# A change to a kernel

A Trainium2 kernel in Tile. Each change is traced through the code before it is run; then its result is given, and at the end why.

## The inputs

From the reference program:

~~~python
D_MODEL = 1024
BATCH = 1
SEQ = 1024
DEPTH = 1
PLE_DIM = 256
NSA_HEADS = 8
NSA_GROUPS = 2
NSA_HPG = NSA_HEADS // NSA_GROUPS
HEAD_DIM = 64
CMP_LEN = 32
CMP_STRIDE = 16
CMP_HIDDEN = 256
SEL_LEN = 64
SEL_TOP = 16
WINDOW = 512
Q_BLOCK = 128
FORCE_SCORE = 1e4
CONV_CH = 512
CONV_WIDTH = 31
D_FF = 2816
FFN_CONV_WIDTH = 3
EPS = 1e-6
NEG = -1e30
NSA_Q = NSA_HEADS * HEAD_DIM
NSA_KV = 3 * 2 * NSA_GROUPS * HEAD_DIM
NSA_GATE = 3 * NSA_HEADS
CONV_IN = 2 * CONV_CH
MERGE = 2 * D_MODEL
N_IN = NSA_Q + NSA_KV + NSA_GATE + CONV_IN + MERGE
IN_SPLITS = (NSA_Q, NSA_Q + NSA_KV, NSA_Q + NSA_KV + NSA_GATE, NSA_Q + NSA_KV + NSA_GATE + CONV_IN)
kernel_name = "hybrid_nsa_conformer_convffn_ple"
_drawn_inputs = setup_inputs
def setup_inputs(seed: int = 0) -> dict:
    key = jax.random.key(seed)
    ks = jax.random.split(key, 32)
    f32 = jnp.float32
    def nrm(k, shape, fan_in):
        return jax.random.normal(k, shape, f32) * (fan_in ** -0.5)
    def gain(k, shape):
        return 1.0 + 0.05 * jax.random.normal(k, shape, f32)
    def small(k, shape):
        return 0.02 * jax.random.normal(k, shape, f32)
    L = DEPTH
    return {
        "x": jax.random.normal(ks[0], (BATCH, SEQ, D_MODEL), f32),
        "p": jax.random.normal(ks[1], (DEPTH, BATCH, SEQ, PLE_DIM), f32),
        "g_mix": gain(ks[2], (L, D_MODEL)),
        "w_in": nrm(ks[3], (L, D_MODEL, N_IN), D_MODEL),
        "cmp_pos_k": small(ks[4], (L, CMP_LEN, HEAD_DIM)),
        "cmp_pos_v": small(ks[5], (L, CMP_LEN, HEAD_DIM)),
        "w_cmp_k1": nrm(ks[6], (L, CMP_LEN * HEAD_DIM, CMP_HIDDEN), CMP_LEN * HEAD_DIM),
        "w_cmp_k2": nrm(ks[7], (L, CMP_HIDDEN, HEAD_DIM), CMP_HIDDEN),
        "w_cmp_v1": nrm(ks[8], (L, CMP_LEN * HEAD_DIM, CMP_HIDDEN), CMP_LEN * HEAD_DIM),
        "w_cmp_v2": nrm(ks[9], (L, CMP_HIDDEN, HEAD_DIM), CMP_HIDDEN),
        "w_o_nsa": nrm(ks[10], (L, NSA_Q, D_MODEL), NSA_Q),
        "conv_w": nrm(ks[11], (L, CONV_WIDTH, CONV_CH), CONV_WIDTH),
        "conv_b": small(ks[12], (L, CONV_CH)),
        "conv_ln_g": gain(ks[13], (L, CONV_CH)),
        "conv_ln_b": small(ks[14], (L, CONV_CH)),
        "w_conv_out": nrm(ks[15], (L, CONV_CH, D_MODEL), CONV_CH),
        "b_conv_out": small(ks[16], (L, D_MODEL)),
        "w_out": nrm(ks[17], (L, D_MODEL, D_MODEL), D_MODEL),
        "g_ffn": gain(ks[18], (L, D_MODEL)),
        "w_up": nrm(ks[19], (L, D_MODEL, 2 * D_FF), D_MODEL),
        "ffn_conv_w": nrm(ks[20], (L, FFN_CONV_WIDTH, 2 * D_FF), FFN_CONV_WIDTH),
        "ffn_conv_b": small(ks[21], (L, 2 * D_FF)),
        "w_down": nrm(ks[22], (L, D_FF, D_MODEL), D_FF),
        "g_ple": gain(ks[23], (L, D_MODEL)),
        "w_ple_gate": nrm(ks[24], (L, D_MODEL, D_MODEL), D_MODEL),
        "w_ple": nrm(ks[25], (L, PLE_DIM, D_MODEL), PLE_DIM),
        "g_final": gain(ks[26], (D_MODEL,)),
    }
def setup_inputs(seed=0):
    import zlib
    import numpy as np
    out = dict(_drawn_inputs(seed))
    spreads = {}
    factors = {'g_mix': 2.765,
     'cmp_pos_k': 23.535,
     'cmp_pos_v': 23.793,
     'conv_b': 4.653,
     'conv_ln_g': 2.965,
     'conv_ln_b': 8.0,
     'b_conv_out': 5.347,
     'ffn_conv_b': 3.941,
     'g_ple': 28.101}
    for name, (base, spread) in spreads.items():
        noise = np.random.default_rng([zlib.crc32(name.encode()), seed]).standard_normal(out[name].shape)
        drawn = base * np.exp(spread * noise) if base else spread * noise
        out[name] = __import__('jax').numpy.asarray(drawn.astype(out[name].dtype))
    for name, factor in factors.items():
        out[name] = (out[name] * factor).astype(out[name].dtype)
    return out
~~~

## The kernel

This version passes the check below. Parts that the changes do not touch are left out, as marked.

~~~python
from contextlib import ExitStack
import numpy as np
import concourse.bass as bass
import concourse.tile as tile
from concourse import mybir
from concourse._compat import with_exitstack
from concourse.masks import make_identity
F32 = mybir.dt.float32
F32R = mybir.dt.float32r
AF = mybir.ActivationFunctionType
ALU = mybir.AluOpType
AX = mybir.AxisListType
T = 1024
D = 1024
NF = 22
NEG = -1e30
EPS = 1e-6
C_CW = 0
C_CB = C_CW + 4 * 31
C_BO = C_CB + 4
C_FW = C_BO + 8
C_FB = C_FW + 44 * 3
C_PK = C_FB + 44
C_PV = C_PK + 16
C_GM = C_PV + 16
C_N = C_GM + 8
@with_exitstack
def tile_hybrid_block(ctx: ExitStack, tc: tile.TileContext, a: dict, out: bass.AP):
    nc = tc.nc
    PS = bass.MemoryType.PSUM
    const = ctx.enter_context(tc.tile_pool(name="const", bufs=1))
    small = ctx.enter_context(tc.tile_pool(name="small", bufs=4))
    wp = ctx.enter_context(tc.tile_pool(name="wp", bufs=2))
    dp = ctx.enter_context(tc.tile_pool(name="dp", bufs=1, space=bass.MemoryType.DRAM))
    cnt = [0]
    def nm(s):
        cnt[0] += 1
        return f"{s}{cnt[0]}"
    def pin(ins):
        return tc.keep_in_program_order(ins)
    class Pool:
        def __init__(self, name, bufs, **kw):
            self.stack = ExitStack()
            self.pool = self.stack.enter_context(tc.tile_pool(name=name, bufs=bufs, reuse_waits="tile", **kw))
        def __call__(self, shape, tag, dt=F32, **kw):
            return self.pool.tile(shape, dt, tag=tag, name=nm(tag), **kw)
        def close(self):
            self.stack.close()
    def weave(*lists):
        items = []
        for li, (l, lo, hi) in enumerate(lists):
            for j, f in enumerate(l):
                items.append((lo + (hi - lo) * (j + 0.5) / len(l), li, f))
        for _, _, f in sorted(items, key=lambda x: x[:2]):
            f()
    cv = const.tile([128, C_N], F32, name="cv")
    ident = const.tile([128, 128], F32, name="ident")
    make_identity(nc, ident)
    nhalf = const.tile([128, 32], F32, name="nhalf")[:, 0:1]
    nc.gpsimd.memset(nhalf, -0.5)
    order, pools = [], {"wp": wp}
    raws, made, raw_of, pair_of = [], [], {}, {}
    ahead = [2]
    lo_eng = [nc.vector]
    def w_fetch():
        while order and len(raws) < ahead[0]:
            key, src, n, pl, th, tl = order.pop(0)
            raw = wp.tile([128, n], F32, tag="wr", bufs=3, name=nm("wr"))
            nc.sync.dma_start(raw if len(src.shape) == 2 else raw.rearrange("p (c n) -> p c n", c=src.shape[1]), src)
            raws.append((key, raw, n, pl, th, tl))
    def w_split(after=None, before=None):
        w_fetch()
        if raws and raws[0][3] in pools:
            key, raw, n, pl, th, tl = raws.pop(0)
            hi = pools[pl].tile([128, n], F32R, tag=th, name=nm("wh"))
            lo = pools[pl].tile([128, n], F32R, tag=tl, name=nm("wl"))
            if before is not None:
                nc.gpsimd.tensor_copy(hi[:, 0:1], before)
            nc.scalar.activation(hi, raw, AF.Copy)
            if after is not None:
                nc.gpsimd.tensor_copy(lo.rearrange("p (c n) -> p c n", n=512)[:, :, 0], after.to_broadcast([128, n // 512]))
            for c0 in range(0, n, 512):
                cs = slice(c0, min(c0 + 512, n))
                lo_eng[0].tensor_tensor(lo[:, cs], raw[:, cs], hi[:, cs], op=ALU.subtract)
            raw_of[key] = raw
            made.append((key, (hi, lo)))
    def w_get(key):
        while not made:
            assert order or raws, key
            w_split()
        k, w = made.pop(0)
        assert k == key, (k, key)
        return w
    def add_w(key, src, n, pl="wp", th="wh", tl="wl"):
        order.append((key, src, n, pl, th, tl))
    def w_half(name, c):
        if c % 2 == 0:
            pair_of[name] = w_get((name, c // 2))
        return tuple(w[:, 512 * (c % 2):512 * (c % 2) + 512] for w in pair_of[name])
    def add_z(c):
        add_w(("z", c), a["w_z"][c], 1024)
    NDENSE, NFILL = 8, 6
    gate_chunks = list(range(16, 32))
# ... lines 104 to 108 left out
    for j, (k0, nk) in enumerate(((0, 3), (3, 3), (6, 2))):
        add_w(("v", j), a["w_v"][:, 280 * k0:280 * (k0 + nk)], 280 * nk, "qo", "q", "q")
    for c in [0, 1] + gate_chunks[NDENSE:NDENSE + NFILL] + [2, 3] + gate_chunks[NDENSE + NFILL:]:
        add_z(c)
    EARLY, NE = (3,), 4
    def add_pairs(name, src):
        for c in range(0, 8, 2):
            add_w((name, c // 2), src[c:c + 2].rearrange("c p n -> p c n"), 1024)
    add_pairs("co", a["w_co"])
    add_pairs("o", a["w_o"])
    def add_pw(js, *pool):
        held = None
        for j in js:
            if held != j // 2:
                add_w(("p", j // 2), a["p_t"][j // 2], 1024, *pool)
                held = j // 2
            add_w(("pl", j), a["w_pl"][j % 2], 1024, *pool)
    LATE = [j for j in range(4) if j not in EARLY]
    add_pw(LATE, "pp", "p", "p")
    add_w(("up", 0), a["w_up"][0], 1024, "wu")
    add_pw(EARLY)
    for j in range(1, NF):
        add_w(("up", j), a["w_up"][j], 1024)
    def split_psum(hi, lo, ps):
        nc.scalar.activation(hi, ps, AF.Copy)
        nc.vector.tensor_sub(lo, ps, hi)
    def mm(o, l, r, s, e):
        nc.tensor.matmul(o, l, r, start=s, stop=e, skip_group_check=True)
    def mm3(outs, wh, wl, movs, first, last):
        for j, (mh, ml) in enumerate(movs):
            mm(outs[j], wh, mh, first, False)
            mm(outs[j], wh, ml, False, False)
        for j, (mh, ml) in enumerate(movs):
            mm(outs[j], wl, mh, False, last)
    def rms_a(xt, gb, un):
        ss = small.tile([128, 1], F32, tag="ss", name=nm("ss"))
        nc.scalar.activation(un, xt, AF.Square, accum_out=ss)
        ms = small.tile([128, 1], F32, tag="ms", name=nm("ms"))
        nc.vector.tensor_scalar(ms, ss, 1.0 / D, EPS, op0=ALU.mult, op1=ALU.add)
        rs = small.tile([128, 1], F32, tag="rs", name=nm("rs"))
        nc.gpsimd.tensor_tensor(rs, ms, nhalf, op=ALU.pow)
        nc.vector.scalar_tensor_tensor(un, xt, rs, gb, op0=ALU.mult, op1=ALU.mult)
    psum = [Pool("ps1", 8, space=PS)]
    def tt_():
        return psum[0]([128, 512], "t")
    def tr4(src):
        pt = tt_().rearrange("p (k t) -> p k t", k=4)
        for k in range(4):
            nc.tensor.transpose(pt[:, k], src[:, 128 * k:128 * k + 128], ident)
        return pt
    def tr_split(src, dst, i):
        c0 = (i % 4) * 128
        pt = tr4(src)
        for kk in range(2):
            hi, lo = dst[kk]
            split_psum(hi[:, :, c0:c0 + 128], lo[:, :, c0:c0 + 128], pt[:, 2 * kk:2 * kk + 2])
    def bcast_row(pl, tag, idx, **kw):
        g = pl([128, D], tag, **kw)
        nc.scalar.dma_start(g, a["gains"][idx:idx + 1, :].partition_broadcast(128))
        return g
    def half_tiles(pl, tag, n):
        return [(pl([128, 2, 512], tag, F32R), pl([128, 2, 512], tag, F32R)) for _ in range(n)]
    gt_d = dp.tile([16, 128, T], F32, name="gt_d")
    bp_d = dp.tile([8, 128, T], F32, name="bp_d")
    pw_d = dp.tile([8, 128, D], F32, name="pw_d")
    kv_d = dp.tile([6, 128, T], F32, name="kv_d")
    y_d = dp.tile([8, 128, 512], F32, name="y_d")
    h_d = dp.tile([8, 128, D], F32, name="h_d")
    a_d = dp.tile([8, NF // 2, 128, 512], F32, name="a_d")
    o_d = dp.tile([4, 128, T], F32, name="o_d")
    ac = Pool("ac", 1, side="right")
    cw2 = ac([128, 172], "cw2")[:, 0:124]
    qo = Pool("qo", 6, side="right")
    pools["qo"] = qo.pool
    up_ = Pool("up", 16, side="right")
    kv = Pool("kv", 2)
    l2 = Pool("l2", 13)
    def s2(shape, dt=F32):
        return l2(shape, "s", dt)
    u = [half_tiles(up_, "u", 4) for _ in range(2)]
    xs = {}
    sq = s2([128, D])
    def a_load(i):
        xs[i] = s2([128, D])
        nc.sync.dma_start(xs[i], a["x"][i * 128:(i + 1) * 128, :])
    def a_norm(i):
        ss = small.tile([128, 1], F32, tag="ss", name=nm("ss"))
        nc.scalar.activation(sq, xs[i], AF.Square, accum_out=ss)
        ms = small.tile([128, 1], F32, tag="ms", name=nm("ms"))
        nc.vector.tensor_scalar(ms, ss, 1.0 / D, EPS, op0=ALU.mult, op1=ALU.add)
        rs = small.tile([128, 1], F32, tag="rs", name=nm("rs"))
        nc.gpsimd.tensor_tensor(rs, ms, nhalf, op=ALU.pow)
        for n in range(2 if i < 4 else 1):
            cs = slice(512 * n, 512 * n + 512) if i < 4 else slice(0, D)
            nc.vector.tensor_scalar(xs[i][:, cs], xs[i][:, cs], rs, None, op0=ALU.mult)
        return rs
    def a_tr(i, pt, k):
        c0 = 128 * (i % 4)
        nc.tensor.transpose(pt[:, c0:c0 + 128], xs[i][:, 128 * k:128 * k + 128], ident)
    def a_out(th, pt, k):
        hi, lo = u[th][k // 2]
        g = cv[:, C_GM + k:C_GM + k + 1]
        nc.scalar.activation(hi[:, k % 2], pt, AF.Copy, scale=g)
        nc.vector.scalar_tensor_tensor(lo[:, k % 2], pt, g, hi[:, k % 2], op0=ALU.mult, op1=ALU.subtract)
    def zsteps(z, w, th, nk=8, src=None, split=1):
        wh, wl = w
        srcs = src or u
        def step(k):
            sl = slice(128 * k, 128 * k + 128)
            movs = []
            for h in th:
                hi, lo = srcs[h][k // 2]
                movs.append((hi[:, k % 2], lo[:, k % 2]))
            mm3([z[h] for h in th], wh[:, sl], wl[:, sl], movs, k == 0, k == nk - 1)
            if k == split:
                w_split()
# ... lines 225 to 227 left out
    def drain(n):
        for _ in range(n):
            if bg:
                bg.pop(0)()
    def run(steps, rate=0.0):
        for f in steps:
            f()
            owed[0] += rate
            drain(int(owed[0]))
            owed[0] -= int(owed[0])
    def zchunk(c):
        w = w_get(("z", c))
        z = [tt_(), tt_()]
        return z, zsteps(z, w, (0, 1))
    HS = [slice(0, 512), slice(512, 1024)]
    acc = []
    TAPS = 0.9
    def glu_gate(zg):
        tg = s2([128, T])
        for h in range(2):
            nc.scalar.activation(tg[:, HS[h]], zg[h], AF.Tanh, scale=0.5)
        return tg
# ... lines 250 to 258 left out
        def tap(s):
            nc.vector.scalar_tensor_tensor(ac[:, s:], c[:, :T - s], cw2[:, w0 + 30 - s:w0 + 31 - s],
                                           ac[:, s:], op0=ALU.mult, op1=ALU.add)
# ... lines 262 to 285 left out
    def a_late(k):
        pts.append(tt_())
        for i in range(4):
            a_tr(i, pts[k], k)
# ... lines 290 to 294 left out
    def a2_tr(i, k):
        if k not in pt2:
            pt2[k] = tt_()
        a_tr(i, pt2[k], k)
# ... lines 299 to 303 left out
        aa.append(lambda i=i: rs8.update({i: a_norm(i)}))
# ... lines 305 to 316 left out
    ahead[0] = 3
# ... lines 318 to 344 left out
    def cmp_w(which):
        cmp["w", which] = [s2([128, 4, 256]) for _ in range(4)]
        for q4 in range(4):
            nc.sync.dma_start(cmp["w", which][q4], a["w_cmp1"][which, q4])
    def cmp_h(which):
# ... lines 350 to 360 left out
        hb = small.tile([128, 2], F32, tag="hb", name=nm("hb"))
# ... lines 362 to 366 left out
        nc.scalar.activation(x2, x1, AF.Square, scale=0.044715 ** 0.5)
# ... lines 368 to 394 left out
    def cmp_z(which):
        z, st = zchunk(4 + which)
        run(st, TAPS)
        cmp_w(which)
        cmp_e(which, z)
    cmp_z(0)
    def gate_end(c, z, t):
        for h in range(2):
            nc.scalar.activation(t[:, HS[h]], z[h], AF.Tanh, scale=0.5)
        nc.scalar.dma_start(gt_d[c - 16], t)
    side = {1: [lambda: cmp_h(0)], 3: [lambda: cmp_h(1), lambda: cmp_o(0)], 5: [lambda: cmp_o(1)]}
# ... lines 406 to 409 left out
        weave(([lambda f=f: run([f], TAPS) for f in st], 0, 1), (side.get(j, []), 0, 1))
# ... lines 411 to 414 left out
    def ln_a(i):
# ... lines 416 to 419 left out
        st = small.tile([128, 6], F32, tag="st", name=nm("st"))
        nc.vector.bn_stats(st, pt)
        mv = small.tile([128, 2], F32, tag="mv", name=nm("mv"))
        nc.vector.bn_aggr(mv, st)
        ms = small.tile([128, 1], F32, tag="ms", name=nm("ms"))
        nc.vector.tensor_scalar(ms, mv[:, 1:2], EPS, None, op0=ALU.add)
        rs = small.tile([128, 1], F32, tag="rs", name=nm("rs"))
        nc.gpsimd.tensor_tensor(rs, ms, nhalf, op=ALU.pow)
# ... lines 428 to 435 left out
    KS, KW, V = {}, {}, {}
# ... lines 437 to 442 left out
    for br in range(2):
# ... lines 444 to 447 left out
        for th in range(2):
            for g in range(2):
                src = z[th][64 * g:64 * g + 64]
                off = 64 if br == 0 and g == 0 else 0
                KK = KS[g] if br == 0 else KW[g]
# ... lines 453 to 461 left out
        hi, lo = w_get(("v", j))
# ... lines 463 to 485 left out
    weave(([lambda i=i: v_tile(i) for i in range(8)], 0, 1), ([lambda i=i: ln_a(i) for i in range(6)], 0, 1))
# ... lines 487 to 489 left out
    Q = [[None] * 4 for _ in range(2)]
    def q_end(c, z):
        for th in range(2):
            q = qo([128, 2, 512], "q", F32R)
            Q[th][c] = q
            for hh in range(2):
                src = z[th][64 * hh:64 * hh + 64]
                nc.scalar.activation(q[0:64, hh], src, AF.Copy)
                nc.scalar.activation(q[64:128, hh], src, AF.Copy)
                nc.vector.tensor_sub(q[64:128, hh], src, q[64:128, hh])
    z, st = zchunk(0)
    weave((st, 0, 1), ([lambda i=i: ln_a(i) for i in (6, 7)], 0, 1))
# ... lines 502 to 521 left out
    at = Pool("at", 6)
    O = [[None] * 4 for _ in range(2)]
    obank, cbank = {}, {}
    LAG = 3
    pend = []
    def later(f):
        pend.append(f)
        while len(pend) > LAG:
            pend.pop(0)()
    def segments(n):
        m = -(-n // 512)
        res, s = [], 0
        for j in range(m):
            e = n if j == m - 1 else (n * (j + 1) // m) // 2 * 2
            res.append((s, e))
            s = e
        return res
# ... lines 539 to 552 left out
    def qk_steps(un):
        i, g = un.i, un.g
        KK = KS[g] if un.br == 1 else KW[g]
        th, t0 = i // 4, 128 * (i % 4)
        def step(h, si):
            if h == 0 and si == 0:
                un.mx = as_([128, 2, 8], "mx")
                if un.br == 1:
                    un.S = at([128, 2, T], "S1", bufs=2)
                    if un.hp == 0:
                        cbank[i] = (at([128, 4, 64], "cs", bufs=2), as_([128, 4], "cmx"))
                else:
                    un.S = at([128, 2, 640], "S2", bufs=2)
            S = un.S[:, h]
            q = Q[th][2 * g + un.hp][:, h, t0:t0 + 128]
            s, e = un.segs[si]
            ps = tt_()
            mm(ps[:, 0:e - s], q, KK[0][:, un.k0 + s:un.k0 + e], True, False)
            mm(ps[:, 0:e - s], q, KK[1][:, un.k0 + s:un.k0 + e], False, True)
            o = 0
            if un.nc and si == 0:
                o = un.nc
                C, cmx = cbank[i]
                hd = 2 * un.hp + h
                nc.vector.tensor_tensor_reduce(out=C[:, hd], in0=ps[:, 0:64], in1=cm[:, i], scale=0.125,
                                               scalar=-3e38, op0=ALU.add, op1=ALU.max,
                                               accum_out=cmx[:, hd:hd + 1])
            n = e - s - o
            d = slice(s + o - un.nc, e - un.nc)
            mxo = un.mx[:, h, si:si + 1]
            mask = None
            if si == un.nseg - 1:
                mask = dm[:, 512 - n:512]
            elif un.br == 2 and i >= 4 and si == 0:
                mask = em[:, 0:n]
            if mask is not None:
                nc.vector.tensor_tensor_reduce(out=S[:, d], in0=ps[:, o:e - s], in1=mask, scale=0.125,
                                               scalar=-3e38, op0=ALU.add, op1=ALU.max, accum_out=mxo)
            else:
                nc.vector.tensor_scalar(S[:, d], ps[:, o:e - s], 0.125, -3e38, op0=ALU.mult, op1=ALU.max,
                                        accum_out=mxo)
        return [(lambda h=h, si=si: step(h, si)) for h in range(2) for si in range(un.nseg)]
    NAHEAD = 2
    def norm(un, b):
        d = un.S[:, :, 256 * b:min(256 * b + 256, 128 * un.nb)]
        nc.gpsimd.tensor_tensor(d, d, un.r.unsqueeze(2).to_broadcast([128, 2, d.shape[2]]), op=ALU.mult)
# ... lines 599 to 602 left out
        def s_max():
            un.ngm = as_([128, 2], "ngm")
            nc.vector.tensor_reduce(un.ngm, un.mx[:, :, 0:un.nseg], axis=AX.X, op=ALU.max, negate=True)
            un.sm = as_([128, 2], "sm")
            un.r = as_([128, 2], "r")
        def s_exp(h):
            nc.scalar.activation(un.S[:, h, 0:nk], un.S[:, h, 0:nk], AF.Exp, bias=un.ngm[:, h:h + 1],
                                 accum_out=un.sm[:, h:h + 1])
        def s_r():
            nc.vector.reciprocal(un.r, un.sm)
            nc.vector.tensor_mul(un.r, un.r, gts[:, i, gi:gi + 2])
        def c_sub():
            C, cmx = cbank[i]
            nc.gpsimd.tensor_tensor(C, C, cmx.unsqueeze(2).to_broadcast([128, 4, 64]), op=ALU.subtract)
            nc.scalar.activation(C, C, AF.Exp)
        def c_norm():
            C, cmx = cbank[i]
            csm, rc = as_([128, 4], "csm"), as_([128, 4], "rc")
            nc.vector.tensor_reduce(csm, C, axis=AX.X, op=ALU.add)
            nc.vector.reciprocal(rc, csm)
            nc.vector.tensor_mul(rc, rc, gts[:, i, g * 4:g * 4 + 4])
            nc.gpsimd.tensor_tensor(C, C, rc.unsqueeze(2).to_broadcast([128, 4, 64]), op=ALU.mult)
# ... lines 625 to 630 left out
    def av_steps(un):
# ... lines 632 to 635 left out
        def bstep(b):
# ... lines 637 to 645 left out
            P = at([128, 2, 512], "P", F32R, bufs=4)
            split_psum(P[:, 0, 0:n], P[:, 1, 0:n], pt[:, 0:n])
            def f():
                if i not in obank:
                    obank[i] = tt_()
                    first = True
                else:
                    first = False
                ob = obank[i][:, 256 * hp:256 * hp + 256]
                for x, blk in enumerate(blks):
                    sb = un.k0 // 128 + blk
                    v = V[g][sb // 4][:, sb % 4, un.br - 1]
                    end = last and b == npair - 1 and x == len(blks) - 1
                    mm(ob, v, P[:, 0, 256 * x:256 * x + 256], first and x == 0, False)
                    mm(ob, v, P[:, 1, 256 * x:256 * x + 256], False, end)
                if last and b == npair - 1:
                    fin(i, g)
            later(f)
        def cstep():
            C, _ = cbank.pop(i)
# ... lines 666 to 669 left out
            P = at([128, 2, 512], "P", F32R, bufs=4)
            split_psum(P[:, 0, 0:256], P[:, 1, 0:256], pt[:, 0:256])
            def f():
                ob = obank[i].rearrange("p (a b t) -> p a b t", a=2, b=2)
                for par in range(2):
                    mm(ob[:, :, par], vcz[:, par, g], P[:, 0, 0:256], False, False)
                    mm(ob[:, :, par], vcz[:, par, g], P[:, 1, 0:256], False, False)
# ... lines 677 to 685 left out
        lo = at([128, 2, 128], "olo", bufs=1)
# ... lines 687 to 699 left out
    WA, WB, WC = 0.5, 3, 0.1
    QK, SM = 3, 2
# ... lines 702 to 730 left out
        def step(k, half):
            if k == 0 and half == 0:
                st["w"] = w_get(("z", c))
                st["z"] = [tt_(), tt_()]
            z, (wh, wl) = st["z"], st["w"]
            sl = slice(128 * k, 128 * k + 128)
            for h in range(2):
                hi, lo = u[h][k // 2]
                if half == 0:
                    mm(z[h], wh[:, sl], hi[:, k % 2], k == 0, False)
                    mm(z[h], wh[:, sl], lo[:, k % 2], False, False)
                else:
                    mm(z[h], wl[:, sl], hi[:, k % 2], False, k == 7)
            if half == 1 and k == 1:
                w_split()
            if half == 1 and k == 7:
                end(c, z)
        return [((0.85, 0.43)[half], lambda k=k, half=half: step(k, half)) for k in range(8) for half in range(2)]
    def gate_fill(c):
        return chunk_fill(c, lambda c, z: gate_end(c, z, at([128, T], "t", bufs=3)))
    def kv_back(g):
        KS[g] = [kv([128, 1088], "ks", F32R) for _ in range(2)]
        KW[g] = [kv([128, T], "kw", F32R) for _ in range(2)]
        for p in range(2):
            nc.gpsimd.tensor_copy(KS[g][p][:, 0:64], kcs[:, g, p])
            nc.gpsimd.dma_start(KS[g][p][:, 64:1088], kv_d[p])
            nc.gpsimd.dma_start(KW[g][p], kv_d[2 + p])
# ... lines 758 to 774 left out
    def swap():
        up_.close()
        hold["o0"] = Pool("o0", 4, side="right")
        hold["cx"] = Pool("cx", 12, side="right")
        for q in (2, 3):
            ln_b0(q, hold["cx"]([128, 2, 512], "p"))
    def o_back():
        for th in range(2):
            for pr in range(2):
                O[th][pr] = hold["o0"]([128, 2, 512], "o", F32R)
                nc.gpsimd.dma_start(O[th][pr].rearrange("p a t -> p (a t)"), o_d[2 * th + pr])
    def ln_b0(q, t=None):
        t = t or at([128, 2, 512], "t", bufs=3)
        for r in range(2):
            hold["y", 2 * q + r] = t[:, r]
            nc.sync.dma_start(t[:, r], y_d[2 * q + r])
    def ln_b1(i):
        if i % 4 == 0:
            c2[i // 4] = half_tiles(hold["cx"], "p", 2)
        tr_split(hold.pop(("y", i)), c2[i // 4], i)
        if i == 5:
            w_split()
    def yb_fill(c):
        st = {}
        def step(k):
            if k == 0:
                st["t"] = at([128, T], "t", bufs=3)
                nc.sync.dma_start(st["t"], gt_d[8 + c])
                w = w_half("co", c)
                st["z"] = [tt_(), tt_()]
                st["s"] = zsteps(st["z"], w, (0, 1), nk=4, src=c2, split=0 if c % 2 == 0 else -1)
            st["s"].pop(0)()
            if k == 3:
                t, ys = st["t"], at([128, T], "t", bufs=3)
                for h in range(2):
                    nc.scalar.activation(ys[:, HS[h]], st["z"][h], AF.Identity, bias=cv[:, C_BO + c:C_BO + c + 1],
                                         scale=0.5)
                    nc.vector.scalar_tensor_tensor(t[:, HS[h]], t[:, HS[h]], 1.0, ys[:, HS[h]],
                                                   op0=ALU.add, op1=ALU.mult)
                nc.sync.dma_start(bp_d[c], t)
        return [(1.3, lambda k=k: step(k)) for k in range(4)]
    def pw_steps(j, tag):
        th, n = divmod(j, 2)
        def step(i):
            if i == 0:
                if hold.get("pk") != (th, tag):
                    hold["pk"] = (th, tag)
                    hold["p"] = w_get(("p", th))
                hold["w"] = w_get(("pl", j))
                w_split()
            (ph, pl), (wh, wl) = hold["p"], hold["w"]
            ps = tt_()
            for k in range(2):
                hs = slice(512 * k + 128 * i, 512 * k + 128 * i + 128)
                mm(ps, ph[:, hs], wh[:, HS[k]], k == 0, False)
                mm(ps, ph[:, hs], wl[:, HS[k]], False, False)
                mm(ps, pl[:, hs], wh[:, HS[k]], False, k == 1)
            o = f2()
            nc.scalar.activation(o, ps, AF.Copy)
            nc.sync.dma_start(pw_d[4 * th + i, :, HS[n]], o)
        return [lambda i=i: step(i) for i in range(4)]
# ... lines 836 to 855 left out
    SEQO = [(op, k) for op in (1, 2, 6, 5, 3, 7, 4) for k in range(4)]
    def s_(k):
        return me([128, 512], "e") if k < 3 else mq[0]([128, 512], "e", bufs=2)
    def x_(m):
        if m >= 26:
            return [me([128, 512], "e", F32R) for _ in range(2)]
        pl, n = (me, 4) if m % 3 < 2 else (mq[0], 3)
        return [pl([128, 512], "x", F32R, bufs=n) for _ in range(2)]
    def w_tile(tag, dt=F32R):
        t = wp.tile([128, 1024], dt, tag=tag, name=nm(tag))
        return t[:, HS[0]], t[:, HS[1]]
    def o_load(q):
        n, k = divmod(q, 4)
        W[n][k] = mw([128, 1024], "w")
        nc.sync.dma_start(W[n][k], a["w_ot"][n, k])
    def blocks(k):
        (a11, a21), (a12, a22) = ([M[2 * k + j][:, HS[h]] for h in range(2)] for j in range(2))
        (b11, b21), (b12, b22) = ([None if W[n][k] is None else W[n][k][:, HS[h]] for h in range(2)] for n in range(2))
        return a11, a21, a12, a22, b11, b21, b12, b22
    def o_s(k):
        a11, a21, _, a22 = blocks(k)[:4]
        s1o[k], s2o[k] = s_(k), s_(k)
        nc.vector.tensor_tensor(s1o[k], a21, a22, op=ALU.add)
        nc.vector.tensor_tensor(s2o[k], s1o[k], a11, op=ALU.subtract)
    def o_t(k):
        b11, _, b12, b22 = blocks(k)[4:]
        t2o[k] = mq[0]([128, 512], "t2", bufs=4)
        nc.vector.tensor_tensor(b11, b12, b11, op=ALU.subtract)
        nc.vector.tensor_tensor(t2o[k], b22, b11, op=ALU.subtract)
        nc.vector.tensor_tensor(b12, b22, b12, op=ALU.subtract)
    def o_prep(m):
# ... lines 887 to 890 left out
        V = nc.vector
        if op == 3:
            V.tensor_tensor(s2o[k], a12, s2o[k], op=ALU.subtract)
        elif op == 7:
            V.tensor_tensor(a21, a11, a21, op=ALU.subtract)
        elif op == 4:
            V.tensor_tensor(b21, b21, t2o[k], op=ALU.subtract)
        x, b = {1: (a11, b11), 2: (a12, b21), 6: (s2o.get(k), t2o.get(k)), 5: (s1o.get(k), b11), 3: (s2o.get(k), b22),
                7: (a21, b12), 4: (a22, b21)}[op]
        if op == 4:
            b2 = mp([128, T], "m", F32R)
            pair_o.append((b2[:, HS[0]], b2[:, HS[1]]))
        elif m % 2 == 0:
            pair_o.extend(zip(w_tile("wh"), w_tile("wl")))
        bh, bl = pair_o.pop(0)
        ah, al = x_(m)
        nc.scalar.activation(bh, b, AF.Copy)
# ... lines 908 to 911 left out
    def ya_steps(z, w, th, split=0):
        wh, wl = w
        def step(k):
            sl = slice(128 * k, 128 * k + 128)
            mm3([z[h] for h in th], wh[:, sl], wl[:, sl], [(O[h][k][:, 0], O[h][k][:, 1]) for h in th],
                k == 0, k == 3)
            if k == split:
                w_split()
        return [(lambda k=k: step(k)) for k in range(4)]
    cx = hold["cx"]
    for c in range(8):
# ... lines 923 to 928 left out
        for th in range(2):
            hs = HS[th]
            nc.vector.scalar_tensor_tensor(M[c][:, hs], ta[:, hs], 1.0, z[th], op0=ALU.add, op1=ALU.mult)
        nc.gpsimd.dma_start(M[c], bp_d[c], accum_op=ALU.add)
        if c in (3, 5, 7):
            o_s((c - 3) // 2)
    cx.close()
    mq.append(Pool("mq", 9))
    hold["o0"].close()
    qo.close()
    ac.close()
    pad = Pool("pad", 1, side="right")
    nc.gpsimd.memset(pad([128, 248], "pad")[:, 0:1], 0.0)
    fp = Pool("fp", 10, side="right")
    pp = Pool("pp", 4, side="right")
    pools["pp"] = pp.pool
    def f4():
        return fp([128, T], "f")
    def f2():
        return fp([128, 512], "s", bufs=5)
    H = [None] * 8
    gffn = f4()
    nc.scalar.dma_start(gffn, a["gains"][1:2, :].partition_broadcast(128))
    ob = {}
    def o_mm(ms, i):
        for m in ms:
            op, k = SEQO[m]
            name, first, r, n = SUMS[op]
            if op in (1, 2) and k == 0:
                ob[name, i] = tt_()
            z = ob[name, i]
            ah, al, bh, bl = ops_o[m]
            ts_ = slice(128 * i, 128 * i + 128)
            mm(z, ah[:, ts_], bh, first and k == 0, False)
            mm(z, ah[:, ts_], bl, False, False)
            mm(z, al[:, ts_], bh, False, k == 3)
            if k == 3:
                hh = H[4 * r + i][:, HS[n]]
                nc.vector.scalar_tensor_tensor(hh, z, 0.5, hh, op0=ALU.mult, op1=ALU.add)
    SUMS = {1: ("A", True, 0, 0), 2: ("E", True, 0, 0), 6: ("A", False, 0, 1), 5: ("E", True, 1, 1),
            3: ("E", False, 0, 1), 7: ("A", False, 1, 1), 4: ("A", False, 1, 0)}
    def pair(pl):
        return pl([128, 4, 512], "T", F32R), pl([128, 4, 512], "T", F32R)
    TO = {}
    nun = {}
    def norm_a(i):
        nun[i] = f4()
        rms_a(H[i], gffn, nun[i])
        nc.sync.dma_start(h_d[i], H[i])
    def put(op, i, src):
        c0 = 128 * (i % 4)
        hi, lo = TO[op]
        hi, lo = hi[:, :, c0:c0 + 128], lo[:, :, c0:c0 + 128]
        src = src.rearrange("p (k t) -> p k t", k=4) if len(src.shape) == 2 else src
        nc.scalar.activation(hi, src, AF.Copy)
        nc.vector.tensor_tensor(lo, src, hi, op=ALU.subtract)
    def put_dma(op, i, src):
        c0 = 128 * (i % 4)
        hi, lo = TO[op]
        hi, lo = hi[:, :, c0:c0 + 128], lo[:, :, c0:c0 + 128]
        nc.scalar.activation(hi, src, AF.Copy)
        nc.scalar.activation(lo, hi, AF.Copy, scale=-1.0)
        nc.gpsimd.dma_start(lo, src, accum_op=ALU.add)
    def norm_b(i, b):
        put(1 + b, i, tr4(nun[i][:, HS[b]]))
    def norm_c(i):
        c0 = 128 * (i % 4)
        cs = slice(c0, c0 + 128)
        p1 = tt_().rearrange("p (k t) -> p k t", k=4)
        for k in range(4):
            nc.tensor.matmul(p1[:, k], nun[i][:, 128 * k:128 * k + 128], ident, start=k == 0, stop=k == 3,
                             is_transpose=True, skip_group_check=True)
        p2 = tr4(nun[i][:, HS[1]])
        def f3():
            return gA([128, 4, 128], "S", bufs=10)
        t3 = f3()
        nc.scalar.activation(t3, p1, AF.Copy)
        for part in TO[1]:
            mm(p1, nid, part[:, :, cs], False, part is TO[1][1])
        t1 = f3()
        nc.scalar.activation(t1, p1, AF.Copy)
        put(5, i, p1)
        t2 = f3()
        nc.vector.tensor_tensor(t2, p2, t1, op=ALU.subtract)
        put(6, i, t2)
        nc.vector.tensor_tensor(t3, p2, t3, op=ALU.subtract)
        put(7, i, t3)
        put(3, i, p2)
        p4 = tt_().rearrange("p (k t) -> p k t", k=4)
        for part in TO[2]:
            mm(p4, pid, part[:, :, cs], part is TO[2][0], part is TO[2][1])
        t4 = f3()
        nc.vector.tensor_tensor(t4, p4, t2, op=ALU.subtract)
        put_dma(4, i, t4)
    def o_steps(lo, hi):
        def step(m):
            op, k = SEQO[m]
            o_prep(m + 2)
            if m < 4 or 8 <= m < 12:
                i = m if m < 4 else m - 4
                H[i] = f4()
                nc.scalar.activation(H[i][:, 0:1], ops_o[m][0].bitcast(F32)[:, 0:1], AF.Copy)
                nc.gpsimd.dma_start(H[i], a["x"][128 * i:128 * i + 128, :])
            if 3 <= m < 7:
                o_t(m - 3)
            if op == 4:
                if k == 0:
                    pools["wu"] = wp
                if k == 2:
                    w_split()
                if k == 3:
                    for i in range(4):
                        o_mm([m - 3, m - 2, m - 1, m], i)
                        if i < 3:
                            norm_a(4 + i)
            elif k == 3:
                for i in range(4):
                    o_mm([m - 1, m], i)
            elif k < 2:
                for i in range(4):
                    o_mm([m], i)
        return [lambda m=m: step(m) for m in range(lo, hi)]
    for m in range(2):
        o_prep(m)
    o_s(3)
    weave((o_steps(0, 20), 0, 1), ([f for j in LATE for f in pw_steps(j, 0)], 0, 0.7))
    pp.close()
    gA4 = Pool("gA4", 4, side="right")
    for op in (1, 2):
        TO[op] = pair(gA4)
    weave((o_steps(20, 28), 0, 1),
          ([f for i in range(4) for f in (lambda i=i: norm_a(i), lambda i=i: norm_b(i, 0), lambda i=i: norm_b(i, 1))],
           0, 0.8))
    mq[0].close()
    me.close()
    mw.close()
    mp.close()
    gB = Pool("gB", 10)
    gA = Pool("gA", 1)
    pn = gA([128, 512], "pn", F32R)
    pid, nid = pn[:, 0:128], pn[:, 128:256]
    nc.scalar.activation(pid, ident, AF.Copy)
    nc.scalar.activation(nid, ident, AF.Copy, scale=-1.0)
    for op in (6, 5, 7, 3, 4):
        TO[op] = pair(gB)
    ORDER = (1, 2, 6, 5, 7, 3, 4)
    WS, vraw, graw, sums = {}, {}, {}, {}
    zg, zv, bank = {}, {}, {}
    def v_load(j):
        if j < NE:
            graw[j] = f4()
            nc.sync.dma_start(graw[j], a["w_up"][j])
        vraw[j] = f4()
        nc.sync.dma_start(vraw[j], a["w_up"][NF + j])
    def gen(j, op):
        if op == 1:
            WS[j, 0] = w_get(("up", j))
        if op <= 2:
            WS[j, op] = tuple(w[:, HS[op - 1]] for w in WS[j, 0])
            return
        g, v = graw.get(j, raw_of["up", j]), vraw[j]
        a11, a12, a21, a22 = g[:, HS[0]], g[:, HS[1]], v[:, HS[0]], v[:, HS[1]]
        if op == 4:
            src = a22
        else:
            src = f2() if op != 5 else None
            if op == 6:
                s1 = f2()
                sums[j] = (s1, src)
                nc.vector.tensor_tensor(s1, a21, a22, op=ALU.add)
                nc.vector.tensor_tensor(src, s1, a11, op=ALU.subtract)
            elif op == 5:
                src = sums[j][0]
            elif op == 7:
                nc.vector.tensor_tensor(src, a11, a21, op=ALU.subtract)
            elif op == 3:
                nc.vector.tensor_tensor(src, a12, sums[j][1], op=ALU.subtract)
        hi, lo = gA([128, 512], "S", F32R, bufs=10), gA([128, 512], "S", F32R, bufs=10)
        nc.scalar.activation(hi, src, AF.Copy)
        nc.vector.tensor_tensor(lo, src, hi, op=ALU.subtract)
        WS[j, op] = (hi, lo)
    def prod(j, op):
        nb, first, last = {1: ("A", True, True), 2: ("B", True, True), 6: ("A", False, True), 5: ("E", True, True),
                           7: ("A", False, True), 3: ("E", False, True), 4: ("A", False, True)}[op]
        if first:
            bank[j, nb] = tt_()
        z = bank[j, nb]
        wh, wl = WS.pop((j, op))
        th, tl = TO[op]
        for k in range(4):
            sl = slice(128 * k, 128 * k + 128)
            mm(z, wh[:, sl], th[:, k], first and k == 0, False)
            mm(z, wh[:, sl], tl[:, k], False, False)
            mm(z, wl[:, sl], th[:, k], False, k == 3)
        if op == 1:
            zg[j] = f4()
        if op == 5:
            zv[j] = f4()
        d = (zg if op in (1, 2, 6, 3) else zv)[j][:, HS[op not in (1, 2, 4)]]
        if op in (1, 6, 5, 4):
            nc.scalar.activation(d, z, AF.Copy)
        else:
            nc.vector.tensor_add(d, z, d)
        if op == 4:
            conv_g(j)
        if op == 5:
            conv_v(j - 1)
    def conv_g(j):
        o = conv3(j, zg[j])
        nc.scalar.activation(o, o, AF.Gelu_apprx_tanh)
        zg[j] = o
    def conv_v(j):
        if j >= 0:
            o = conv3(NF + j, zv[j])
            (nc.gpsimd if j < NF - 1 else nc.vector).tensor_tensor(o, zg[j], o, op=ALU.mult)
            spill(j, o, nc.scalar if j < NF - 1 else nc.gpsimd)
    even = {}
    def spill(j, o, q):
# ... lines 1147 to 1155 left out
        s1, s2, s4 = f2(), f2(), f2()
        nc.vector.tensor_tensor(s1, e1, o1, op=ALU.add)
        nc.vector.tensor_tensor(e1, e0, e1, op=ALU.subtract)
        nc.vector.tensor_tensor(s2, s1, e0, op=ALU.subtract)
# ... lines 1160 to 1162 left out
    def conv3(c, z):
        o = f4()
        wc = C_FW + 3 * c
        nc.scalar.activation(o, z, AF.Identity, bias=cv[:, C_FB + c:C_FB + c + 1], scale=cv[:, wc + 2:wc + 3])
        nc.vector.scalar_tensor_tensor(o[:, 1:], z[:, :T - 1], cv[:, wc + 1:wc + 2], o[:, 1:],
                                       op0=ALU.mult, op1=ALU.add)
        nc.vector.scalar_tensor_tensor(o[:, 2:], z[:, :T - 2], cv[:, wc:wc + 1], o[:, 2:],
                                       op0=ALU.mult, op1=ALU.add)
        return o
    PG = {m: q for q, m in enumerate([*range(30, 45, 2), *range(54, 69, 2)])}
    vp = []
    NK = NF // 2
    SEQ = [(op, k) for op in (1, 2, 6, 5, 3, 7, 4) for k in range(NK)]
    raw_a, raw_b, raw_c, ops_a, ops_b, t1, t2, t3 = ({} for _ in range(8))
    pair_b, wg, wgr = [], {}, {}
    def v_():
        return vp[0]([128, 512], "v")
    def load(src):
        r = gd([128, 512], "r", bufs=10)
        nc.sync.dma_start(r, src)
        return r
    def a_tile():
        return gd([128, 512], "a", F32R)
    def d_load(m):
        if m >= len(SEQ):
            return
        op, k = SEQ[m]
        raw_a[m] = load(a_d[op, k])
        be, bo = a["w_dn"][2 * k], a["w_dn"][2 * k + 1]
        if op == 1:
            raw_b[m] = load(be[:, HS[0]])
        elif op == 2:
            raw_b[m] = load(bo[:, HS[0]])
            raw_c[m] = load(be[:, HS[1]])
        elif op == 6:
            raw_b[m] = load(bo[:, HS[1]])
        elif op == 3:
            raw_b[m] = load(bo[:, HS[1]])
        elif op == 4:
            raw_b[m] = load(bo[:, HS[0]])
    def h_load(m):
# ... lines 1204 to 1208 left out
        if op in (1, 6, 5, 4) and 4 <= k < 8:
            _, _, r, n = SUMS[op]
            i = 4 * r + k - 4
            if op in (1, 5):
                H[i] = f4()
            if op == 1:
                nc.gpsimd.tensor_copy(H[i][:, 0:1], ops_a[m][0].bitcast(F32)[:, 0:1])
# ... lines 1216 to 1218 left out
    def d_keep(m):
        k = SEQ[m][1]
        t1[k] = v_()
        nc.scalar.activation(t1[k], raw_c.pop(m), AF.Copy)
    def d_prep(m):
        if m >= len(SEQ):
            return
        op, k = SEQ[m]
        if m % 2 == 0:
            pair_b.extend(zip(w_tile("wh"), w_tile("wl")))
        hi, lo = pair_b.pop(0)
        if op == 5:
            b = t1.pop(k)
        elif op == 7:
            b = t3.pop(k)
        else:
            b = raw_b.pop(m)
        if op == 2:
            c, t3[k] = raw_c.pop(m), v_()
            nc.vector.tensor_sub(t1[k], c, t1[k])
            nc.scalar.activation(t3[k], c, AF.Copy)
        elif op == 6:
            t2[k] = v_()
            nc.vector.tensor_sub(t2[k], b, t1[k])
            b = t2[k]
        elif op == 3:
            nc.vector.tensor_sub(t3[k], b, t3[k])
        elif op == 4:
            nc.vector.tensor_sub(b, b, t2.pop(k))
        nc.scalar.activation(hi, b, AF.Copy)
        nc.vector.tensor_tensor(lo, b, hi, op=ALU.subtract)
        ops_b[m] = (hi, lo)
        x = raw_a.pop(m)
        hi, lo = a_tile(), a_tile()
        nc.scalar.activation(hi, x, AF.Copy)
# ... lines 1254 to 1258 left out
                d_keep(m)
        if m - 1 in PG:
            q = PG[m - 1]
            r = wgr.pop(q)
            hi, lo = vp[0]([128, 512], "v", F32R), vp[0]([128, 512], "v", F32R)
            pin(nc.scalar.activation(hi, r, AF.Copy))
            pin(nc.vector.tensor_tensor(lo, r, hi, op=ALU.subtract))
            wg[q] = (hi, lo)
    bk = {}
    early = [[lambda j=j: (gen(j, 1), gen(j, 2), prod(j, 1)), lambda j=j: prod(j, 2)] for j in range(NE)]
    early.insert(1, [f for j in EARLY for f in pw_steps(j, 1)])
    early = [f for l in early for f in l]
    prep = [f for i in range(4, 8) for f in (lambda i=i: i == 7 and norm_a(i), lambda i=i: norm_c(i))]
    prep.insert(7, lambda: v_load(0))
    prep.insert(8, lambda: gen(0, 6))
    weave((early, 0, 1), (prep, 0, 0.5))
    for op in ORDER[3:]:
        gen(0, op)
    for j in range(NF):
        if j + 1 < NF:
            v_load(j + 1)
        for op in ORDER:
            more = j + 1 < NF and (op > 2 or j + 1 >= NE)
            if op > 2 or j >= NE:
                prod(j, op)
            if j == NF - 1 and op == 2:
                gA4.close()
                gd = Pool("gd", 8, side="right")
                for m in range(6):
                    d_load(m)
                for m in range(4):
                    d_prep(m)
            if more:
                gen(j + 1, op)
    gA.close()
    gB.close()
    def d_mm(ms, i):
        for m in ms:
            op, k = SEQ[m]
            name, first, r, n = SUMS[op]
# ... lines 1299 to 1310 left out
    def n_a(i):
        nun[i] = wp.tile([128, D], F32, tag="wr", bufs=3, name=nm("un"))
        rms_a(H[i], gple, nun[i])
    def n_b(i):
        un = nun.pop(i)
        nn[i] = [vp[0]([128, 4, 128], "v", F32R) for _ in range(4)]
        for b in range(2):
            split_psum(nn[i][b], nn[i][2 + b], tr4(un[:, HS[b]]))
    vp.append(Pool("vp", 50))
    for m in range(4):
        d_keep(m)
    gple = gfin = None
    for m, (op, k) in enumerate(SEQ):
        if m > 0:
# ... lines 1325 to 1329 left out
        if m == 4 * NK:
            gple, gfin = f4(), f4()
            for g, r in ((gple, 2), (gfin, 3)):
                pin(nc.sync.dma_start(g, a["gains"][r:r + 1, :].partition_broadcast(128)))
        if k < NK - 2:
            for i in range(4):
                d_mm([m], i)
        elif k == NK - 1:
            for i in range(4):
                d_mm([m - 1, m], i)
                if op == 4 and i < 3:
                    n_b(i) if i < 2 else None
                    n_a(i + 2) if i < 2 else None
        if op == 7 and k in (2, 6):
            n_a(k // 4)
    def gate_out(i):
# ... lines 1346 to 1353 left out
        ss = small.tile([128, 3], F32, tag="ss2", name=nm("ss"))
        fo = wp.tile([128, D], F32, tag="wh", name=nm("fo"))
        steps = []
        def prod(j, k):
            c0, c1 = pieces[j]
            zj = z[j][:, 0:c1 - c0]
            nh, nl = nq[k // 4][:, k % 4], nq[2 + k // 4][:, k % 4]
            wh, wl = (w[:, c0 % 512:(c1 - 1) % 512 + 1] for w in wg[8 * (c0 // 512) + k])
            mm(zj, nh, wh, k == 0, False)
            mm(zj, nh, wl, False, False)
            mm(zj, nl, wh, False, k == 7)
# ... lines 1365 to 1377 left out
        def end():
            m = len(pieces) - 1
            ms = small.tile([128, 1], F32, tag="ms", name=nm("ms"))
# ... lines 1381 to 1385 left out
            rs = small.tile([128, 1], F32, tag="rs", name=nm("rs"))
# ... lines 1387 to 1416 left out
    def kc(w):
        k, c = w.shape
        return w.reshape(k // 128, 128, c).transpose(1, 0, 2).reshape(128, -1)
# ... lines 1420 to 1437 left out
    def col(v):
        return v.reshape(-1, 128).T
# ... lines 1440 to 1449 left out
def kernel(**inputs):
# ... lines 1451 to 1455 left out
    for name, arr in arrays.items():
        feed[f"in_{name}_dram"] = arr
        aps[name] = nc.dram_tensor(f"in_{name}_dram", arr.shape, mybir.dt.from_np(arr.dtype),
                                   kind="ExternalInput").ap()
    o = nc.dram_tensor("out_0_dram", (T, D), F32, kind="ExternalOutput").ap()
# ... lines 1461 to 1465 left out
~~~

## The check

Each version is built for the chip and then run in the instruction-level simulator with its race detector on. The run must end, and the outputs must be finite and agree with the reference within bounds. A version can fail by a data race, a semaphore race, a deadlock, NaN or inf, wrong values, a read of memory that it has not written, or a refusal by the build. The simulator fills memory that was never written with NaN and refuses most reads of bytes that still belong to an earlier tile. Tile gives a tile its slot at its first write; tiles of one tag take their slots in the order in which the code first writes them, while other ready work may be reordered; a deadlock over slots is found when the kernel is built. The race detector takes semaphore waits and drains, with what follows from them, as order. Queue order serves between TensorE's matmuls and transposes, except in the row-tile case below; on another engine it does not order a compute instruction's write after an earlier compute instruction's read, whatever the distance. It also counts as data races, when nothing orders them, two engines on one PSUM bank and 32-partition quadrant, reads included; two matmuls from different row tiles of one tiling mode into one bank and quadrant; and two Pool instructions in which different Q7 cores both read or both write the same 16 partitions, the cores being counted from each operand's start partition. A wait on an engine's compute instruction covers its earlier compute instructions. Most reads of SBUF or PSUM bytes last written under another tensor's name are refused, padding included.

## Change 1, to the kernel above

~~~diff
--- before.py
+++ after.py
@@ -940,6 +940,7 @@
     pad = Pool("pad", 1, side="right")
     nc.gpsimd.memset(pad([128, 248], "pad")[:, 0:1], 0.0)
     fp = Pool("fp", 10, side="right")
+    gA4 = [Pool("gA4", 2, side="right")]
     pp = Pool("pp", 4, side="right")
     pools["pp"] = pp.pool
     def f4():
@@ -969,11 +970,24 @@
             3: ("E", False, 0, 1), 7: ("A", False, 1, 1), 4: ("A", False, 1, 0)}
     def pair(pl):
         return pl([128, 4, 512], "T", F32R), pl([128, 4, 512], "T", F32R)
-    TO = {}
+    TO = {1: pair(gA4[0])}
     nun = {}
-    def norm_a(i):
-        nun[i] = f4()
-        rms_a(H[i], gffn, nun[i])
+    sq = {}
+    def norm_s(i, n):
+        if n == 0 or i not in nun:
+            nun[i] = nun.get(i) or f4()
+        ss = small.tile([128, 1], F32, tag="ss", name=nm("ss"))
+        nc.scalar.activation(nun[i][:, HS[n]], H[i][:, HS[n]], AF.Square, accum_out=ss)
+        ms = small.tile([128, 1], F32, tag="ms", name=nm("ms"))
+        nc.vector.tensor_scalar(ms, ss, 1.0 / D, sq.pop(i, EPS), op0=ALU.mult, op1=ALU.add)
+        sq[i] = ms
+    def norm_a(i, n=1):
+        norm_s(i, n)
+        rs = small.tile([128, 1], F32, tag="rs", name=nm("rs"))
+        nc.gpsimd.tensor_tensor(rs, sq[i], nhalf, op=ALU.pow)
+        for h in range(2):
+            nc.vector.scalar_tensor_tensor(nun[i][:, HS[h]], H[i][:, HS[h]], rs, gffn[:, HS[h]],
+                                           op0=ALU.mult, op1=ALU.mult)
         nc.sync.dma_start(h_d[i], H[i])
     def put(op, i, src):
         c0 = 128 * (i % 4)
@@ -1040,10 +1054,12 @@
                     for i in range(4):
                         o_mm([m - 3, m - 2, m - 1, m], i)
                         if i < 3:
-                            norm_a(4 + i)
+                            norm_a(4 + i, 0)
             elif k == 3:
                 for i in range(4):
                     o_mm([m - 1, m], i)
+                    if op == 7:
+                        norm_s(4 + i, 1)
             elif k < 2:
                 for i in range(4):
                     o_mm([m], i)
@@ -1053,9 +1069,8 @@
     o_s(3)
     weave((o_steps(0, 20), 0, 1), ([f for j in LATE for f in pw_steps(j, 0)], 0, 0.7))
     pp.close()
-    gA4 = Pool("gA4", 4, side="right")
-    for op in (1, 2):
-        TO[op] = pair(gA4)
+    gA4.append(Pool("gA5", 2, side="right"))
+    TO[2] = pair(gA4[1])
     weave((o_steps(20, 28), 0, 1),
           ([f for i in range(4) for f in (lambda i=i: norm_a(i), lambda i=i: norm_b(i, 0), lambda i=i: norm_b(i, 1))],
            0, 0.8))
@@ -1268,7 +1283,7 @@
     early = [[lambda j=j: (gen(j, 1), gen(j, 2), prod(j, 1)), lambda j=j: prod(j, 2)] for j in range(NE)]
     early.insert(1, [f for j in EARLY for f in pw_steps(j, 1)])
     early = [f for l in early for f in l]
-    prep = [f for i in range(4, 8) for f in (lambda i=i: i == 7 and norm_a(i), lambda i=i: norm_c(i))]
+    prep = [f for i in range(4, 8) for f in (lambda i=i: i == 7 and norm_a(i, 0), lambda i=i: norm_c(i))]
     prep.insert(7, lambda: v_load(0))
     prep.insert(8, lambda: gen(0, 6))
     weave((early, 0, 1), (prep, 0, 0.5))
@@ -1282,7 +1297,8 @@
             if op > 2 or j >= NE:
                 prod(j, op)
             if j == NF - 1 and op == 2:
-                gA4.close()
+                gA4.pop().close()
+                gA4.pop().close()
                 gd = Pool("gd", 8, side="right")
                 for m in range(6):
                     d_load(m)
~~~

### Trace

**Step 1. The diff, hunk by hunk.**
- Hunk 1 opens `Pool("gA4", 2, side="right")` between `fp` and `pp`. It holds two "T" tiles of [128, 4, 512] fp32r, 8 KiB per partition each.
- Hunk 2 fills `TO[1]` at once and replaces `rms_a` with `norm_s(i, n)` and `norm_a(i, n=1)`. These touch tag "f" of `fp` (10 slots), tags "ss", "ms" and "rs" of `small` (4 slots each), and the dicts `nun` and `sq`.
- Hunk 3 makes the op 4 call `norm_a(4 + i, 0)` and adds `norm_s(4 + i, 1)` for i = 0..3 at op 7, k = 3.
- Hunk 4 replaces the pool opened after `pp.close()` with "gA5", two slots, for `TO[2]`.
- Hunk 5 makes the prep call `norm_a(7, 0)`.
- Hunk 6 closes the two pools with `gA4.pop().close()` twice.

**Step 2. Do the pools nest, and is there room?** The right side stacks pad, fp, gA4, pp. `pp.close()` comes before gA5 is opened, and at the end the first `pop()` returns gA5 and the second gA4. That is last in, first out. While `pp` lives the right side carries 16 KiB more per partition. Of the pools open on the left at that time, `me`, `mw` and `mp` are opened in lines left out, so no total can be formed. `TO[1]` is first written by `put` in `norm_b(0, 0)`, before any read in `prod`.

**Step 3. Is the half of H that each early call squares final?** `SEQO` runs ops 1, 2, 6, 5, 3, 7, 4 with four k each, so op 7 is m = 20..23 and op 4 is m = 24..27. By `SUMS`, rows 4–7 receive columns HS[1] from op 5 and op 7, and columns HS[0] from op 4 only. At m = 23, `o_mm([m - 1, m], i)` adds the last term to HS[1] of H[4+i] before `norm_s(4 + i, 1)` reads it. `norm_a(4 + i, 0)` at m = 27 follows the op 4 addition. The values for rows 4–7 are right: the second call takes `sq.pop(i, EPS)` as its addend.

**Step 4. Are the new operands legal?** `tensor_scalar(ms, ss, 1.0 / D, sq.pop(i, EPS), ...)` takes one immediate and one [128, 1] fp32 pointer scalar. The Trainium skill's page on VectorE allows a [P, 1] operand read per partition. The Square writes fp32 into SBUF with an accumulator output, as `a_norm` does. `nun.get(i) or f4()` is the form `t = t or at(...)` in `ln_b0`, so a held tile is kept.

**Step 5. Is the sum complete for rows 0–3?** The fill calls `norm_a(i)` with n = 1. For i = 0, `norm_s(0, 1)` finds no `nun[0]`, allocates it and squares only `H[0][:, HS[1]]`. `sq.pop(0, EPS)` gives EPS, because `norm_s` is new and its only other caller works on `4 + i`. So `ms` is half the sum over D, and `rs` comes out about 1.4 times too large for 512 of the 1024 rows. That scale reaches `nun`, then `TO[1]` and `TO[2]`, then the gated FFN. If the kernel runs to its end, this is a wrong value well beyond rounding.

**Step 6. The weave order of the second half.** Steps m = 20..27 sit at (j + 0.5)/8: 0.0625, 0.1875, 0.3125, 0.4375 (m = 23), 0.5625, 0.6875, 0.8125, 0.9375 (m = 27). The twelve fills sit at 0.8(j + 0.5)/12: `norm_a(0)` 0.033, `norm_a(1)` 0.233, `norm_a(2)` 0.433, `norm_a(3)` 0.633. The code order is therefore norm_a(0), norm_a(1), norm_a(2), then the four `norm_s(4..7, 1)` of m = 23, then norm_a(3), then norm_a(4..6, 0) at m = 27, then norm_a(7, 0) in prep.

**Step 7. Can tag "ms" serve that order with four slots?** `small` has bufs=4. Norms 0, 1 and 2 each leave an `ms` whose last reader is their own `pow`, so those slots come free. At m = 23 four tiles are written: ms4, ms5, ms6, ms7, each kept by `sq[i] = ms`. Their next reader is `sq.pop(i, EPS)` inside `norm_s(i, 0)`, at m = 27 for rows 4–6 and in prep for row 7. All four slots are now held.

Next in code order is the `ms` of `norm_a(3)`. It needs a slot, and the first that could come free is ms4's. The reader of ms4 is the `tensor_scalar` of `norm_s(4, 0)`, which writes its own new `ms` tile. That tile is of the same tag and comes after `norm_a(3)`'s in code order, so it cannot be first written before it. Row 3's `ms` waits for the release of ms4, and that release waits for an instruction placed behind row 3's `ms`. Rows 5, 6 and 7 stand further back in the same order. The cycle is closed.

**Step 8. Does tag "f" meet the same wall?** The ten slots first hold gffn, H[0..7] and nun[0]. Norms 0–2 free H[0..2], and `norm_b` frees nun[0..2]. By `norm_a(3)` the tiles that cannot be free are gffn (read up to `norm_a(7, 0)`), H[3], H[4..7] and nun[4..7]: 1 + 1 + 4 + 4 = 10. nun[3] would be the eleventh. H[4] is freed only after `norm_a(4, 0)`, whose "ss" tile comes after the "ss" of `norm_a(3)`, and that one is first written by the same Square that needs nun[3]. This is a second cycle over slots, independent of "ms". Before the change nun[4..6] came after nun[3], and no `ms` outlived its own norm.

**Step 9. Could reordering of ready work open either cycle?** Ops 4's matmuls can run ahead, since they use the bank `ob["A", i]` that already exists. That makes H[4] final, but its Square still writes an "ss" tile and its `tensor_scalar` an "ms" tile, both bound to code order. Nothing outside these norms releases gffn, H[3..7], nun[4..7] or ms4..ms7.

**Step 10. Weighing.** Two faults stand. The half sum for rows 0–3 would give wrong values, but only in a kernel that builds and runs. The slot cycles in "ms" and "f" are found while the build places the tiles, on every schedule, because they follow from tag order and slot counts. The forecast is that the build will stop with a deadlock at row 3's norm.

Verdict before the run: it deadlocks (chance of passing: 2 in 100).

### Result

The version deadlocked.

~~~text
DeadlockException: Deadlock detected!
Tile f1666_8576 (needed by I-8578, InstActivation from kernel.py::980) is waiting for a slot of tag 'f' of pool 'fp' (bufs=10); all of that tag's slots are held by f1489_7755, f1533_7891, f1569_8077, f1574_8108, f1585_8150, f1590_8169, f1649_8513, f1652_8525, f1655_8537, f1658_8549.
Tile wh1718_8823 (needed by I-8825, InstActivation from kernel.py::79) is waiting for a slot of tag 'wh' of pool 'wp' (bufs=2); all of that tag's slots are held by wh1675_8608, wh1715_8816.
Tile wr1720_8828 (needed by I-8829, InstDMACopy from kernel.py::69) is waiting for a slot of tag 'wr' of pool 'wp' (bufs=3); all of that tag's slots are held by wr1578_8130, wr1714_8814, wr1717_8821.
If the tiles on a line above must be live at the same time, raise bufs= for their tag or give some of them another tag.
  line 1477, in kernel: with tile.TileContext(nc, schedule_with_timeline_sim=True) as tc:
~~~

## Trying a fix

Step 8 found it: f1666 of tag 'f', wanted by the Square at kernel.py::980, is nun[3], with ten holders. Steps 7 and 5 add the "ms" cycle and the half sum. Early squares need scratch and sums outside "f" and "ms"; rows 0–3 need full-width squares.

~~~diff
--- before.py
+++ after.py
@@ -975,12 +975,16 @@
     sq = {}
     def norm_s(i, n):
-        if n == 0 or i not in nun:
-            nun[i] = nun.get(i) or f4()
+        cs = HS[n] if n or i in sq else slice(0, D)
+        if n:
+            d = f2()
+        else:
+            nun[i] = f4()
+            d = nun[i][:, cs]
         ss = small.tile([128, 1], F32, tag="ss", name=nm("ss"))
-        nc.scalar.activation(nun[i][:, HS[n]], H[i][:, HS[n]], AF.Square, accum_out=ss)
-        ms = small.tile([128, 1], F32, tag="ms", name=nm("ms"))
+        nc.scalar.activation(d, H[i][:, cs], AF.Square, accum_out=ss)
+        ms = small.tile([128, 1], F32, tag="mv" if n else "ms", name=nm("ms"))
         nc.vector.tensor_scalar(ms, ss, 1.0 / D, sq.pop(i, EPS), op0=ALU.mult, op1=ALU.add)
         sq[i] = ms
-    def norm_a(i, n=1):
+    def norm_a(i, n=0):
         norm_s(i, n)
         rs = small.tile([128, 1], F32, tag="rs", name=nm("rs"))
~~~

The f-tag order is again nun[0] to nun[7]. The early squares take short-lived "s" tiles, and the four kept sums fit the four "mv" slots, whose printed users have ended. Rows 0–3 square all of D; rows 4–7 add HS[0] to HS[1]. The added 16 KiB beside pp only equals the old gA4 total of 32 KiB. Left-out users of these tags and a value fault hidden by the deadlock remain risks, so passing is likely. Chance of passing: 85 in 100.

The patched version passed the check.

The run confirms that the slot cycles are gone and that the values are within bounds; it tested the scratch, the "mv" sums and the full-width default together, so none is proven alone, and the version was not run on a chip. The patch cures the fault. It keeps the early half squares and gives up the early claim on the "f" tiles and on the "ms" slots. Placing `norm_a(3)` ahead of m = 23 would be another place to mend the "f" order, untried. It would not be enough alone: ms4 to ms7 would still hold all four "ms" slots when the `tensor_scalar` of `norm_s(4, 0)`, the last reader of ms4, needs a fifth.

## Why change 1 failed

The rule that decides the case comes from the check: tiles of one tag are first written in the order in which the code writes them, so a tile waits for a slot even when the instructions that would release one stand behind it. Before the change each norm took its "f" tile in row order, summed the full row at once and kept no `ms` past its own `pow`.

On a chip. The build stops while the instructions are being ordered, so no program exists and nothing reaches a chip.

The trace in hindsight. The forecast of a deadlock at row 3's norm was right, and Step 8 decided it. Step 7's cycle over "ms" follows from the code too, but the message does not name it, because the `tensor_scalar` that first writes row 3's `ms` needs the blocked Square's "ss" first; no run tested it apart from the "f" cycle. Step 2 left its space total open because of left-out lines. Step 5's half sum for rows 0 to 3 is sound from the code and was never run. The patched version avoids it: `norm_a` defaults to n = 0, and a row without a kept sum squares all of D.

To carry over. When part of a computation is moved ahead of other work that uses the same tags, list per tag the tiles live at the next first write in code order and compare the count with bufs; where a slot must come free, check that at least one holder can be released without the waiting tile. A holder cannot be if its release needs an instruction that depends on that tile, through data or through a tile of any tag that must be first written after one still blocked.
